# A change to a kernel

A Trainium2 kernel in Tile. Each change is traced through the code before it is run; then its result is given, and at the end why.

## The inputs

From the reference program:

~~~python
D_MODEL = 1024
BATCH = 1
SEQ = 512
DEPTH = 2
RW_HEADS = 8
RW_HEAD_DIM = 64
RW_WIDTH = RW_HEADS * RW_HEAD_DIM
RW_DECAY_LORA = 64
RW_ICLR_LORA = 64
RW_GATE_LORA = 128
RW_COLS = 3 * RW_WIDTH + RW_DECAY_LORA + RW_ICLR_LORA + RW_GATE_LORA
RW_GN_EPS = 64e-5
DA_HEADS = 4
DA_HEAD_DIM = 64
DA_WIDTH = DA_HEADS * 2 * DA_HEAD_DIM
DA_COLS = 3 * DA_WIDTH
DA_BLOCK = 128
GD_HEADS = 4
GD_HEAD_DIM = 128
GD_WIDTH = GD_HEADS * GD_HEAD_DIM
GD_CONV = 4
GD_CHUNK = 64
GD_COLS = 3 * GD_WIDTH + 2 * GD_HEADS + GD_WIDTH
N_BRANCH = 3
BRANCH_WIDTH = 512
GATE_COLS = N_BRANCH * D_MODEL
IN_COLS = RW_COLS + DA_COLS + GD_COLS + GATE_COLS
D_FF = 2816
ALPHA = (2.0 * DEPTH) ** 0.25
BETA = (8.0 * DEPTH) ** -0.25
kernel_name = "hybrid_rwkv7_diffattn_gdn_macaron_deepnorm"
F32 = jnp.float32
~~~

## The kernel

This version passes the check below. Parts that the changes do not touch are left out, as marked.

~~~python
import math
from collections import deque
from contextlib import ExitStack
import concourse.bass as bass
import concourse.tile as tile
from concourse import mybir
from concourse._compat import with_exitstack
F32 = mybir.dt.float32
F32R = mybir.dt.float32r
I32 = mybir.dt.int32
ACTF = mybir.ActivationFunctionType
ALU = mybir.AluOpType
AX = mybir.AxisListType
D = 1024
T = 512
NT = T // 128
KD = D // 128
DEPTH = 2
DFF = 2816
NF = DFF // 128
RWW = 512
RW_COLS = 1792
# ... lines 23 to 25 left out
ALPHA = (2.0 * DEPTH) ** 0.25
LN_EPS = 1e-5
GN_EPS = 64e-5
GROUPS = [(0, 6), (6, 12), (12, 18), (18, 22)]
EARLY = 3
ORDER = []
for _c in "RDRDRRDGGDGG":
    _n = "RDG".index(_c)
    ORDER.append((_n, sum(n == _n for n, _ in ORDER)))
UNIT_COLS = [lambda h: [128 * c for c in (h, 4 + h, 8 + h)],
             lambda h: [DA0 + 128 * c for c in (h, 4 + h, 8 + h)],
             lambda h: [GD0 + 128 * c for c in (4 + h, h, 8 + h)] + [GD0 + 1544 + 128 * h]]
EWF = 3
AB = 1
AHEAD = 2
LOADED = 1
BLK = 8 * (16 * 128 + 16)
WIDTH = 4
CAP = 1300.0
PJB = 3
T2B = 50
WRB = 4
WPB = 3
class Queue:
    def __init__(self, eng, cost, est):
        self.eng, self.cost, self.est, self.t = eng, cost, est, 0.0
        self.last, self.inorder = None, False
    def __getattr__(self, op):
        f = getattr(self.eng, op)
        def call(*args, **kw):
            r = f(*args, **kw)
            self.est.log(self, op, args, kw)
            self.order(r.ins)
            return r
        return call
    def order(self, ins):
        if self.inorder and self.last is not None:
            self.est.tc.add_manual_dep(ins, self.last.name, mybir.DependencyInfo(
                mybir.DependencyClass.NoSync, mybir.DependencyReason.DATA), reason="order")
        self.last = ins
class Estimate:
    WAIT = 120.0
    def __init__(self, tc):
        nc = tc.nc
        self.tc = tc
        q = lambda eng, cost: Queue(eng, cost, self)
        self.nc, self.ready, self.stage = nc, {}, 0.0
        self.tensor = q(nc.tensor, self.c_pe)
        self.vector = q(nc.vector, lambda op, n, k: 70 + n * (0.52 if op in ("tensor_scalar", "tensor_copy") else 1.04))
        self.scalar = q(nc.scalar, self.c_act)
        self.gpsimd = q(nc.gpsimd, lambda op, n, k: 600 + 150 * n if k.get("op") == ALU.pow else 150 + 2.1 * n)
        self.sync = q(nc.sync, None)
        self.pe = self.tensor
        self.queues = (self.tensor, self.vector, self.scalar, self.gpsimd)
    @staticmethod
    def free(ap):
        n = 1
        for d in ap.shape[1:]:
            n *= d
        return n
    def c_pe(self, op, n, k):
        m = k["out"].shape[0]
        if op == "transpose":
            return 107
        if k["rhs"].dtype == F32R:
            return n / 2.4 / (1 if m > 32 else 4)
        return max(107, n / 0.6) / (1 if m > 64 else 1.7 if m > 32 else 2.7)
    def c_act(self, op, n, k):
        return 80 + n / 1.2 + (94 if any(hasattr(k.get(x), "tensor") for x in ("scale", "bias")) else 0)
# ... lines 95 to 111 left out
class Net:
    def __init__(self, ctx, tc, a):
# ... lines 114 to 117 left out
        pool = lambda name, bufs, **k: ctx.enter_context(tc.tile_pool(name=name, bufs=bufs, **k))
# ... lines 119 to 121 left out
        self.wp = pool("wp", WPB)
        self.t2p = pool("t2", T2B)
        self.smp = pool("sm", 2)
        self.prm = pool("prm", 1)
        self.ps = pool("ps", 8 - PJB, space=bass.MemoryType.PSUM)
        self.consts()
    def t2(self, shape=(128, 512), dt=F32, name="t2"):
        return self.t2p.tile(list(shape), dt, tag="t2", name=name)
    def psum(self, shape=(128, 512), name="ps"):
        return self.ps.tile(list(shape), F32, tag="ps", name=name)
    def sm(self, n, name, bufs=None):
        return self.smp.tile([128, n], F32, tag=name, name=name, bufs=bufs)
    def m128(self, name):
        return self.smp.tile([128, 128], F32, tag="m", name=name, bufs=12)
    def mm(self, out, lhsT, rhs, **kw):
        return self.nc.tensor.matmul(out, lhsT, rhs, **kw)
    def tr(self, out, in_, ident):
        return self.nc.tensor.transpose(out, in_, ident)
    def consts(self):
        nc, c = self.nc, self.const
        P = 128
        self.ones = c.tile([P, P], F32, name="ones")
        nc.gpsimd.memset(self.ones, 1.0)
        self.ident = c.tile([P, P], F32, name="ident")
        nc.gpsimd.affine_select(out=self.ident, in_=self.ones, pattern=[[-1, P]], compare_op=ALU.is_equal,
                                fill=0.0, base=0, channel_multiplier=1)
        self.eps_t = {}
        self.wlast = None
    def more_consts(self):
        nc, c = self.nc, self.const
        P = 128
        def tri(name, sign, base):
            m = c.tile([P, P], F32, name=name)
            nc.gpsimd.affine_select(out=m, in_=self.ones, pattern=[[-sign, P]], compare_op=ALU.is_ge,
                                    fill=0.0, base=base, channel_multiplier=sign)
            return m
        self.m_gt = tri("m_gt", 1, -1)
        self.m_le = tri("m_le", -1, 0)
        self.r_gt, self.r_le = (c.tile([P, P], F32R, name=n) for n in ("r_gt", "r_le"))
        nc.gpsimd.tensor_copy(out=self.r_gt, in_=self.m_gt)
        nc.gpsimd.tensor_copy(out=self.r_le, in_=self.m_le)
        self.r_id = c.tile([P, P], F32R, name="r_id")
        nc.gpsimd.tensor_copy(out=self.r_id, in_=self.ident)
        self.neg = c.tile([P, 2, 2, P], F32R, name="neg")
# ... lines 166 to 169 left out
        def pair(name, src, r0):
            m = c.tile([P, P], F32, name=name)
            nc.gpsimd.tensor_copy(out=m, in_=src)
            nc.gpsimd.memset(m[r0:r0 + 64, 64 - r0:128 - r0], 0.0)
            return m
        self.b_gt = pair("b_gt", self.m_gt, 64)
        self.m3 = c.tile([P, 3, 64], F32, name="m3")
# ... lines 177 to 181 left out
        self.bd = c.tile([P, P], F32, name="bd")
# ... lines 183 to 185 left out
        b, nb = 16, P // 32
        self.lev = c.tile([P, P], F32, name="lev")
# ... lines 188 to 197 left out
        for _ in range(3):
# ... lines 199 to 203 left out
        self.ndist = c.tile([P, 512], F32, name="ndist")
# ... lines 205 to 208 left out
        self.mhalf = c.tile([P, 16], F32, name="mhalf")
        nc.gpsimd.memset(self.mhalf, -0.5)
    def bc(self, m, n):
        return m[:, None, :].to_broadcast([128, n, m.shape[-1]])
# ... lines 213 to 225 left out
    def w(self):
        self.ahead(AHEAD + 1)
        return self.ready.popleft()
    def ahead(self, n, split=True):
        while self.plan and len(self.ready) + len(self.raw) < n + LOADED:
            self.raw.append(self.load(*self.plan.popleft()))
        while split and self.raw and len(self.ready) < n:
            self.ready.append(self.parts(*self.raw.popleft()))
    def load(self, src, nk):
        raw = self.wrp.tile([128, 1024], F32, tag="wr", name="wr")[:, 0:nk * src.shape[1]]
        self.nc.sync.dma_start(out=raw.rearrange("p (k c) -> p k c", k=nk), in_=src.rearrange("(k p) c -> p k c", p=128))
        return raw, nk
    def parts(self, raw, nk, early=False):
        nc = self.nc
        n = raw.shape[-1]
        if n == 32 * KD:
            raw = raw.rearrange("p (k c) -> p k c", k=nk)[:, :, 0:8]
            w = self.wp.tile([128, 1024], F32R, tag="wh", name="wab")[:, 0:16 * KD].rearrange("p (k c) -> p k c", k=nk)
# ... lines 244 to 248 left out
        else:
            hi, lo = ([self.wp.tile([128, 1024], F32R, tag=t, name=t)[:, 0:n]] for t in ("wh", "wl"))
# ... lines 251 to 256 left out
    def plan_col(self, wd, c0):
        (self.plan if self.nearly >= EARLY else self.first).append((wd[:, c0:c0 + 128], 8))
        self.nearly += 1
    def plan_out(self, wd, k0, n):
        for half in range(2):
            for kp in range(0, n, 2):
                self.plan.append((wd[(k0 + kp) * 128:(k0 + kp + 2) * 128, 512 * half:512 * half + 512], 2))
    def plan_ffn(self, w_in, w_out):
        self.nearly = 0
        for g0, g1 in GROUPS:
            for j in range(g0, g1):
                self.plan_col(w_in, 128 * j)
                self.plan_col(w_in, DFF + 128 * j)
            self.plan_out(w_out, g0, g1 - g0)
# ... lines 271 to 286 left out
    def mm3(self, out, lh, rh, first, last):
        nc = self.nc
        self.mm(out, lh[0], rh[0], start=first, stop=False)
        self.mm(out, lh[0], rh[1], start=False, stop=False)
        self.mm(out, lh[1], rh[0], start=False, stop=last)
    def split(self, src, name):
        nc = self.nc
        hi = self.t2(dt=F32R, name=name + "h")
        lo = self.t2(dt=F32R, name=name + "l")
        nc.scalar.copy(out=hi, in_=src)
        nc.vector.tensor_tensor(out=lo, in0=src, in1=hi.bitcast(F32), op=ALU.subtract)
        return hi, lo
    HALF = (slice(0, 64), slice(64, 128))
    def halves(self, src, out, scale=1.0):
        nc = self.nc
        for h in range(2):
            a, b = self.HALF[h], self.HALF[1 - h]
            nc.scalar.activation(out=out[h][a], in_=src[a], func=ACTF.Copy, scale=scale)
            nc.vector.scalar_tensor_tensor(out=out[h][b], in0=src[a], scalar=scale, in1=out[h][a].bitcast(F32),
                                           op0=ALU.mult, op1=ALU.subtract)
        return out
    def twice(self, src, name):
        nc = self.nc
        hi = [self.t2(dt=F32R, name=name) for _ in range(2)]
        lo = self.t2(dt=F32R, name=name)
        for h in range(2):
            a, b = self.HALF[h], self.HALF[1 - h]
            nc.scalar.copy(out=hi[h][a], in_=src[a])
            nc.scalar.copy(out=hi[h][b], in_=src[a])
            nc.vector.tensor_tensor(out=lo[a], in0=src[a], in1=hi[h][a].bitcast(F32), op=ALU.subtract)
        return hi, lo
    def mm64(self, out, l, r, h, cl, cr):
        a = self.HALF[h]
        self.mm(out, l[h][:, cl], r[0][h][:, cr], start=True, stop=False)
        self.mm(out, l[h][a, cl], r[1][a, cr], start=False, stop=True)
    def load_lnp(self, g, b):
        t = []
        for s in (g, b):
            for j in range(2):
                r = self.t2(name="lnp")
                self.nc.sync.dma_start(out=r, in_=s[None, 512 * j:512 * j + 512].to_broadcast([128, 512]))
                t.append(r)
        return t
# ... lines 330 to 336 left out
        rs = self.sm(2, "lnrs")
# ... lines 338 to 352 left out
    def new_xT(self):
        self.xTh = self.xp.tile([128, KD, T], F32R, tag="xTh", name="xTh")
        self.xTl = self.xp.tile([128, KD, T], F32R, tag="xTl", name="xTl")
    def transpose_x(self, tt, xt):
        nc = self.nc
        for j in range(2):
            p = self.psum(name="xtp")
            for k in range(4):
                self.tr(p[:, 128 * k:128 * k + 128], xt[j][:, 128 * k:128 * k + 128], self.ident)
            pv = p.rearrange("p (k t) -> p k t", k=4)
            hi = self.xTh[:, 4 * j:4 * j + 4, 128 * tt:128 * tt + 128]
            lo = self.xTl[:, 4 * j:4 * j + 4, 128 * tt:128 * tt + 128]
            nc.scalar.copy(out=hi, in_=pv)
            nc.vector.tensor_tensor(out=lo, in0=pv, in1=hi.bitcast(F32), op=ALU.subtract)
    def proj(self, name="pj"):
        if self.early:
            return self.early.popleft()
        wc = self.w()
        p = self.ps.tile([128, 512], F32, tag="pj", name=name, bufs=PJB)
        for k in range(KD):
            self.mm3(p, (wc[0][k], wc[1][k]), (self.xTh[:, k, :], self.xTl[:, k, :]), k == 0, k == KD - 1)
            if k % 2:
                yield
        return p
    def early_w(self):
        self.ew = [self.parts(*self.load(*self.first.popleft()), early=True) for _ in range(min(EARLY, len(self.first)))]
    def early_proj(self, half):
        s = slice(256 * half, 256 * half + 256)
        for i, wc in enumerate(self.ew):
            if half == 0:
                self.early.append(self.ps.tile([128, 512], F32, tag="pj", name="pe", bufs=PJB))
            for k in range(KD):
                self.mm3(self.early[i][:, s], (wc[0][k], wc[1][k]), (self.xTh[:, k, s], self.xTl[:, k, s]),
                         k == 0, k == KD - 1)
            yield
    def early_all(self, ready):
        g = self.early_proj(0)
        for tt in (2, 3):
            next(g)
            self.transpose_x(tt, ready[tt])
        self.ahead(AHEAD)
        for h in (g, self.early_proj(1)):
            for _ in h:
                pass
        self.ew = []
    @staticmethod
    def last(gen):
        while True:
            try:
                next(gen)
            except StopIteration as e:
                return e.value
    def evict(self, ps, scale, acc, tt, half):
        nc = self.nc
        if acc[tt][half] is None:
            xs = self.t2(name="x")
            nc.sync.dma_start(out=xs, in_=self.res[128 * tt:128 * tt + 128, 512 * half:512 * half + 512])
            acc[tt][half] = xs
        xs = acc[tt][half]
        nc.vector.scalar_tensor_tensor(out=xs, in0=ps, scalar=scale, in1=xs, op0=ALU.mult, op1=ALU.add)
# ... lines 413 to 425 left out
    def last_w(self):
        self.ahead(2)
        w = [[self.ready.popleft() for _ in range(2)]]
        self.ahead(2, False)
        w.append([self.parts(*self.raw.popleft(), early=True) for _ in range(2)])
        return w
# ... lines 432 to 441 left out
        for tt in range(NT):
# ... lines 443 to 483 left out
        def load(tt):
            for j in range(2):
                self.nc.sync.dma_start(out=xt[tt][j], in_=x[128 * tt:128 * tt + 128, 512 * j:512 * j + 512])
# ... lines 487 to 492 left out
        for tt in (2, 3):
# ... lines 494 to 496 left out
        for _ in range(5):
            self.mm(p[:, 0:128], self.ident, self.ident, start=True, stop=True)
        for tt in range(2):
# ... lines 500 to 504 left out
    def params(self, l):
# ... lines 506 to 509 left out
        def put(name, ap):
            nonlocal r
            n = ap.shape[0]
            nc.sync.dma_start(out=rows[r:r + n, :], in_=ap)
            col[name] = r
            r += n
# ... lines 516 to 525 left out
        pt = self.prm.tile([128, 128], F32, tag="pt", name="pt")
        nc.vector.tensor_copy(out=pt, in_=p)
        P = {k: (lambda c0: (lambda j=0: pt[:, c0 + j:c0 + j + 1]))(c) for k, c in col.items()}
        dv = self.prm.tile([128, 32], F32, tag="dv", name="dv")
        dcol = {}
        n = 0
        def derive(name, src, cnt, s1, s2):
            nonlocal n
            c = col[src]
            nc.vector.tensor_scalar(out=dv[:, n:n + cnt], in0=pt[:, c:c + cnt], scalar1=s1, scalar2=s2,
                                    op0=ALU.mult, op1=ALU.add)
            P[name] = (lambda c0: (lambda j=0: dv[:, c0 + j:c0 + j + 1]))(n)
            n += cnt
# ... lines 539 to 552 left out
        self.lora = self.halves(lora, [self.prm.tile([128, RWW], F32R, tag=f"lora{e}", name="lora") for e in range(2)])
        self.gup = [self.prm.tile([128, RWW], F32R, tag=f"gup{e}", name="gup") for e in range(2)]
        nc.scalar.copy(out=self.gup[0], in_=gup)
# ... lines 556 to 560 left out
        ls = self.prm.tile([128, 3], F32, tag="ls", name="ls")
# ... lines 562 to 566 left out
        self.dtb = self.prm.tile([128, 4], F32, tag="dtb", name="dtb")
        self.nea = self.prm.tile([128, 4], F32, tag="nea", name="nea")
# ... lines 569 to 572 left out
    def inverse(self, Ls, whole):
        nc = self.nc
        n = len(Ls)
        r4 = lambda t: t.rearrange("p (n i) -> p n i", n=4)
# ... lines 577 to 582 left out
        B = self.t2((128, 2, 16, 16), name="LX")
# ... lines 584 to 593 left out
        for i in range(15):
            if i % 4 == 3:
                yield
            if i == 7:
                for L in Ls:
                    mLs.append(self.t2(name="imL"))
                    nc.gpsimd.tensor_tensor(out=r4(mLs[-1]), in0=r4(L), in1=self.bc(self.lev, 4), op=ALU.mult)
            m = 15 - i
            t = Tb[:, 0:m * (i + 1)].rearrange("p (a b) -> p a b", a=m)
            nc.vector.tensor_tensor(out=t, in0=Lb[:, i + 1:16, i:i + 1].to_broadcast([32 * n, m, i + 1]),
                                    in1=Xb[:, i:i + 1, 0:i + 1].to_broadcast([32 * n, m, i + 1]), op=ALU.mult)
            nc.vector.tensor_tensor(out=Xb[:, i + 1:16, 0:i + 1], in0=Xb[:, i + 1:16, 0:i + 1], in1=t, op=ALU.subtract)
        nc.sync.dma_start(out=diag(Xd), in_=Xb)
        yield
        X = [self.t2(name="iX") for _ in Ls]
        for e in range(n):
            nc.sync.dma_start(out=r4(X[e]), in_=full(Xd, e))
        yield
        Z = [self.t2(name="iZ") for _ in Ls]
        for e in range(n):
            nc.vector.transpose(out=Z[e], in_=X[e])
        for e in range(n):
            mL = mLs[e]
            p = self.psum(name="ip")
            for b in range(4):
                self.mm(blk(p, b), blk(mL, b), blk(Z[e], b), start=True, stop=True)
            nc.scalar.copy(out=mL, in_=p)
            yield
            pz = self.psum(name="ip")
# ... lines 623 to 625 left out
            nc.vector.transpose(out=X[e], in_=Z[e])
            yield
        for w, at in ((32, (0, 64)),) + (((64, (0,)),) if whole else ()):
            for e in range(n):
                L4, X4, Z4 = r4(Ls[e]), r4(X[e]), r4(Z[e])
                pt = self.t2((128, 4, w), name="ipt")
                ps = []
                for a in at:
                    p = self.psum((128, 4, w), name="ip")
                    for b in range(4):
                        self.mm(p[a:a + w, b, :], L4[a + w:a + 2 * w, b, a:a + w], Z4[a + w:a + 2 * w, b, a + w:a + 2 * w],
                                start=True, stop=True)
                    nc.scalar.copy(out=pt[a:a + w], in_=p[a:a + w])
                yield
                for a in at:
                    p = self.psum((128, 4, w), name="ip")
                    for b in range(4):
                        self.mm(p[a:a + w, b, :], X4[a:a + w, b, a:a + w], pt[a:a + w, b, :], start=True, stop=True)
                    nc.vector.tensor_scalar(out=Z4[a:a + w, :, a + w:a + 2 * w], in0=p[a:a + w], scalar1=-1.0,
                                            scalar2=None, op0=ALU.mult)
                if whole and w == 32:
                    p = self.psum((128, 4, w), name="ip")
                    for b in range(4):
                        self.mm(p[w:2 * w, b, :], pt[0:w, b, :], X4[0:w, b, 0:w], start=True, stop=True)
                    nc.scalar.activation(out=X4[w:2 * w, :, 0:w], in_=p[w:2 * w], func=ACTF.Copy, scale=-1.0)
                yield
        return Z
    def shift(self, p, j):
        nc = self.nc
        t = self.t2(name="sh")
        nc.scalar.activation(out=t, in_=p, func=ACTF.Identity, scale=self.P["omu"](j))
        nc.vector.scalar_tensor_tensor(out=t[:, 1:T], in0=p[:, 0:T - 1], scalar=self.P["mu"](j), in1=t[:, 1:T],
                                       op0=ALU.mult, op1=ALU.add)
        return t
    def rw_col(self, j):
        return self.shift((yield from self.proj()), j)
    def rw_lora(self):
        nc = self.nc
        t = yield from self.rw_col(12)
        nc.scalar.activation(out=t[0:64, :], in_=t[0:64, :], func=ACTF.Tanh)
        self.wdad = self.twice(t, "wdad")
        t = yield from self.rw_col(13)
        nc.scalar.activation(out=t, in_=t, func=ACTF.Tanh, scale=0.5)
        nc.vector.tensor_scalar(out=t, in0=t, scalar1=0.5, scalar2=0.5, op0=ALU.mult, op1=ALU.add)
        self.gd = self.split(t, "gd")
    def tok4(self, src, name):
        p = self.psum(name="tk")
        for tt in range(NT):
            self.tr(p[:, 128 * tt:128 * tt + 128], src[:, 128 * tt:128 * tt + 128], self.ident)
        t = self.t2((128, 4, 128), name=name)
        self.nc.scalar.copy(out=t.rearrange("p a b -> p (a b)"), in_=p)
        return t
    def rw_pair(self, j, r, k, v):
        nc, P, t2 = self.nc, self.P, self.t2
        TT = nc.vector.tensor_tensor
        STT = nc.vector.scalar_tensor_tensor
        cw = -math.exp(-0.5) / 2
        cs = slice(128 * j, 128 * j + 128)
        c8 = lambda t: t.rearrange("p (c i) -> p c i", c=8)
        hv = lambda t, h: t[:, 256 * h:256 * h + 256].rearrange("p (t i) -> p t i", t=2)
# ... lines 686 to 692 left out
        AR = quad("AR")
# ... lines 694 to 696 left out
        for tt in range(NT):
# ... lines 698 to 700 left out
        G = t2(name="G")
# ... lines 702 to 705 left out
        VU, KB = ([t2((128, 4, 128), name=n) for _ in range(2)] for n in ("VU", "KB"))
        p = self.psum((128, 4, 128), "pv2")
        for tt in range(NT):
# ... lines 709 to 717 left out
        E = lw
        nc.scalar.activation(out=E, in_=G, func=ACTF.Exp)
        nc.scalar.activation(out=G, in_=G, func=ACTF.Exp, scale=-1.0)
        Ef = self.sm(8, "Ef", bufs=4)
        nc.gpsimd.tensor_copy(out=Ef, in_=c8(E)[:, :, 63])
        n2 = self.sm(8, "n2", bufs=4)
        nn2 = self.sm(8, "nn2", bufs=4)
        nc.vector.tensor_reduce(out=n2, in_=c8(sq), axis=AX.X, op=ALU.add)
        nc.vector.tensor_scalar(out=n2, in0=n2, scalar1=1e-6, scalar2=None, op0=ALU.add)
        nc.vector.reciprocal(out=n2, in_=n2)
        nc.vector.tensor_scalar(out=nn2, in0=n2, scalar1=-1.0, scalar2=None, op0=ALU.mult)
        be = t2(name="be")
        for h in range(2):
            STT(out=hv(be, h), in0=hv(ta, h), scalar=1.0, in1=AR[h][:, :, 0, :], op0=ALU.add, op1=ALU.mult)
        STT(out=be, in0=be, scalar=0.5, in1=G, op0=ALU.mult, op1=ALU.mult)
        nc.scalar.activation(out=ta, in_=ta, func=ACTF.Identity, scale=P["hka"](j), bias=P["oka"](j))
        TT(out=k, in0=k, in1=ta, op=ALU.mult)
        STT(out=sq, in0=r, scalar=P["r_k"](j), in1=k, op0=ALU.mult, op1=ALU.mult)
        kap = k
        nc.gpsimd.tensor_tensor(out=kap, in0=k, in1=G, op=ALU.mult)
        for h in range(2):
            TT(out=c4(AR[h][:, :, 0, :])[:, :, :, 1:64], in0=c4(AR[h][:, :, 0, :])[:, :, :, 1:64],
               in1=c4(hv(E, h))[:, :, :, 0:63], op=ALU.mult)
            nc.gpsimd.tensor_tensor(out=AR[h][:, :, 1, :], in0=hv(r, h), in1=hv(E, h), op=ALU.mult)
        yield
        pb = self.psum(name="pb")
        self.mm(pb, self.bd, sq, start=True, stop=True)
        bv = v
        TT(out=bv, in0=v, in1=pb, op=ALU.mult)
        Z = []
        for e in range(2):
            rs = slice(64 * e, 64 * e + 64)
            p = self.psum((128, 4, 128), "pL")
            L = t2((128, 4, 128), name="L")
            for tt in range(NT):
                self.mm(p[:, tt, :], AR[tt // 2][rs, tt % 2, 0, :], be[rs, 128 * tt:128 * tt + 128], start=True, stop=True)
                STT(out=L[:, tt, :], in0=p[:, tt, :], scalar=n2[:, 2 * tt + e:2 * tt + e + 1], in1=self.b_gt,
                    op0=ALU.mult, op1=ALU.mult)
            Z.append(L.rearrange("p a b -> p (a b)"))
            yield
        inv = self.inverse(Z, False)
        next(inv)
        yield
        p = self.psum((128, 4, 128), "pk")
        for tt in range(NT):
            self.tr(p[:, tt, :], kap[:, 128 * tt:128 * tt + 128], self.ident)
        for q in range(2):
            qs = slice(64 * q, 64 * q + 64)
            nc.scalar.copy(out=KB[q][qs], in_=p[qs])
        p = self.psum((128, 4, 128), "pb")
        self.mm(p[64:128, 0, :], be[:, 0:64], self.ident, start=True, stop=True)
        for tt in range(1, NT):
            self.tr(p[:, tt, :], be[:, 128 * tt - 64:128 * tt + 64], self.ident)
        nc.scalar.copy(out=KB[0][64:128], in_=p[64:128])
        nc.scalar.copy(out=KB[1][0:64, 0:3], in_=p[0:64, 1:4])
        Z = yield from inv
        S = None
        Y = t2((128, 4, 128), name="Y")
        for tt in range(NT):
            h, tp = tt // 2, tt % 2
            M = t2((128, 2, 3, 64), name="M")
            for e in range(2):
                rs = slice(64 * e, 64 * e + 64)
                pM = self.psum((128, 3, 64), "pM")
                for q in range(2):
                    c = slice(128 * tt + 64 * q, 128 * tt + 64 * q + 64)
                    qs = slice(64 * q, 64 * q + 64)
                    os = slice(64 - 64 * q, 128 - 64 * q)
                    self.mm(pM[qs, 0:2 + q:1 + q, :], kap[rs, c], AR[h][rs, tp, :, qs], start=True, stop=True)
                    self.mm(pM[os, 1 + q, :], be[rs, c], AR[h][rs, tp, 1, qs], start=True, stop=True)
                TT(out=M[:, e], in0=pM, in1=self.m3, op=ALU.mult)
            yield
            R = self.smp.tile([128, 2, 2, 64], F32, tag="R", name="R", bufs=3)
            nb = nn2[:, 2 * tt:2 * tt + 2][:, :, None].to_broadcast([128, 2, 64])
            p = self.psum((128, 2, 64), "pMV")
            for e in range(2):
                for q in range(2):
                    qs = slice(64 * q, 64 * q + 64)
                    self.mm(p[qs, e, :], M[qs, e, 0, :], VU[q][qs, tt, 64 * e:64 * e + 64], start=True, stop=True)
            TT(out=R[:, :, 0, :], in0=p, in1=nb, op=ALU.mult)
            p = self.psum((128, 2, 64), "paT")
            self.tr(p.rearrange("p e i -> p (e i)"), AR[h][:, tp, 0, :], self.ident)
            TT(out=R[:, :, 1, :], in0=p, in1=nb, op=ALU.mult)
            yield
            p = self.psum((128, 128), "pW")
            for e in range(2):
                self.mm(p[64 * e:64 * e + 64, :], R[:, e, 1, :], Z[e][:, 128 * tt:128 * tt + 128], start=True, stop=True)
            W = self.m128("W")
            nc.scalar.copy(out=W, in_=p)
            yield
            Ss = []
            for q in range(2):
                c = 2 * tt + q
                qs = slice(64 * q, 64 * q + 64)
                os = slice(64 - 64 * q, 128 - 64 * q)
                Ss.append(S)
                pU = self.psum((128, 128), "pU")
                for e in range(2):
                    self.mm(pU[os, 64 * e:64 * e + 64], Z[e][:, 64 * c:64 * c + 64], R[:, e, 0, :],
                            start=e == 0, stop=c == 0, skip_group_check=True)
                if c > 0:
                    self.mm(pU[os, :], W[:, qs], S, start=False, stop=True, skip_group_check=True)
                nc.scalar.copy(out=VU[q][os, tt, :], in_=pU[os, :])
                yield
                if c < 7:
                    pS = self.psum((128, 128), "pS")
                    self.mm(pS, KB[q][:, tt, :], VU[q][:, tt, :], start=True, stop=True)
                    Sn = self.smp.tile([128, 128], F32, tag="S", name="S", bufs=8)
                    src = pS
                    if c > 0:
                        src = Sn
                        TT(out=Sn, in0=pS, in1=S, op=ALU.add)
                    S = Sn
                    STT(out=S, in0=src, scalar=Ef[:, c:c + 1], in1=self.bd, op0=ALU.mult, op1=ALU.mult)
                if q == 0:
                    yield
            pY = self.psum((128, 128), "pY")
            for q in range(2):
                qs = slice(64 * q, 64 * q + 64)
                for e in range(2):
                    self.mm(pY[qs, 64 * e:64 * e + 64], M[:, e, 1 + q, :], VU[q][:, tt, 64 * e:64 * e + 64],
                            start=e == 0, stop=Ss[q] is None, skip_group_check=True)
                if Ss[q] is not None:
                    self.mm(pY[qs, :], AR[h][:, tp, 1, qs], Ss[q], start=False, stop=True, skip_group_check=True)
            nc.scalar.copy(out=Y[:, tt, :], in_=pY)
        yield
        st = self.sm(16, "gn")
        Yg = Y.rearrange("p t (e i) -> p (t e) i", e=2)
        b64 = lambda t: t[:, :, None].to_broadcast([128, 8, 64])
        nc.vector.tensor_reduce(out=st[:, 0:8], in_=Yg, axis=AX.X, op=ALU.add)
        nc.vector.tensor_scalar(out=st[:, 0:8], in0=st[:, 0:8], scalar1=1.0 / 64, scalar2=None, op0=ALU.mult)
        TT(out=Yg, in0=Yg, in1=b64(st[:, 0:8]), op=ALU.subtract)
        sq = t2((128, 8, 64), name="ysq")
        nc.scalar.activation(out=sq, in_=Yg, func=ACTF.Square)
# ... lines 852 to 854 left out
        yield
        TT(out=Yg, in0=Yg, in1=b64(st[:, 8:16]), op=ALU.mult)
        yield
        p = self.psum(name="pyT")
        for tt in range(NT):
            self.tr(p[:, 128 * tt:128 * tt + 128], Y[:, tt, :], self.ident)
        pg = self.psum(name="pgl")
        self.mm3(pg, [t[:, cs] for t in self.gup], self.gd, True, True)
        y = t2(name="y")
        nc.scalar.activation(out=y, in_=p, func=ACTF.Identity, scale=P["ln_g"](j), bias=P["ln_b"](j))
        TT(out=y, in0=y, in1=bv, op=ALU.add)
        TT(out=y, in0=y, in1=pg, op=ALU.mult)
        self.ys[0][j] = y
    def gdn_ab(self):
        nc = self.nc
        w = self.w()
        p = self.ps.tile([128, 512], F32, tag="pj", name="pab", bufs=PJB)
        for k in range(KD):
            self.mm(p[0:16, :], w[k], self.xTh[:, k, :], start=k == 0, stop=False)
            self.mm(p[0:16, :], w[k], self.xTl[:, k, :], start=False, stop=k == KD - 1)
            if k % 4 == 3:
                yield
        ab = self.t2((128, 512), name="ab")[0:16]
        nc.scalar.copy(out=ab, in_=p[0:16])
        self.active.append([3, self.gdn_scalars(ab), 0.0])
    def gdn_scalars(self, ab):
# ... lines 881 to 883 left out
        for tt in range(NT):
# ... lines 885 to 888 left out
        sm = lambda n: self.prm.tile([128, 4, 4], F32, tag=n, name=n)
        V = nc.vector
# ... lines 891 to 910 left out
        gh = self.prm.tile([128, 4, 4], F32R, tag="gh", name="gh")
# ... lines 912 to 920 left out
        self.eG = self.prm.tile([128, 3, 16], F32, tag="eG", name="eG")
        nc.scalar.activation(out=self.eG, in_=p3, func=ACTF.Exp)
    def gdn_conv(self, ct):
        nc, P, t2 = self.nc, self.P, self.t2
        STT = nc.vector.scalar_tensor_tensor
# ... lines 926 to 933 left out
        STT(out=t, in0=t, scalar=1.0, in1=c, op0=ALU.add, op1=ALU.mult)
        return t
    def gdn_z(self):
        p = yield from self.proj("pz")
        sz = self.t2(name="sz")
        self.nc.scalar.activation(out=sz, in_=p, func=ACTF.Tanh, scale=0.5)
        self.nc.vector.scalar_tensor_tensor(out=sz, in0=sz, scalar=1.0, in1=p, op0=ALU.add, op1=ALU.mult)
        return sz
    def gdn_head(self, h, k, q, v, sz):
        nc, P, t2 = self.nc, self.P, self.t2
        TT = nc.vector.tensor_tensor
        STT = nc.vector.scalar_tensor_tensor
        KQ = [k, q]
# ... lines 947 to 962 left out
        TT(out=bs, in0=nrm[:, 0:4], in1=self.beta[:, :, h], op=ALU.mult)
        TT(out=bn2, in0=bs, in1=nrm[:, 0:4], op=ALU.mult)
        TT(out=kws, in0=bn2, in1=eG[:, 0, :], op=ALU.mult)
# ... lines 966 to 968 left out
        L = t2((128, 4, 128), name="gL")
        iT = t2((128, 4, 128), name="giT")
        for tp in range(2):
# ... lines 972 to 997 left out
        Z, = yield from self.inverse([L.rearrange("p a b -> p (a b)")], True)
        S = None
        O = t2((128, 4, 128), name="gO")
        for tt in range(NT):
            s = slice(128 * tt, 128 * tt + 128)
            z = Z[:, s]
            rv = self.m128("rv")
            nc.vector.tensor_scalar(out=rv, in0=Vt[:, tt, :], scalar1=bs[:, tt:tt + 1], scalar2=0.5,
                                    op0=ALU.mult, op1=ALU.mult)
            if tt > 0:
                rk = self.m128("rk")
                nc.vector.tensor_scalar(out=rk, in0=Kt[:, tt, :], scalar1=kws[:, tt:tt + 1], scalar2=-1.0,
                                        op0=ALU.mult, op1=ALU.mult)
                yield
                pw = self.psum((128, 128), "pgw")
                self.mm(pw, rk, z, start=True, stop=True)
                nw = self.m128("nw")
                nc.scalar.copy(out=nw, in_=pw)
            yield
            pv = self.psum((128, 128), "pv")
            self.mm(pv, z, rv, start=True, stop=tt == 0)
            if tt > 0:
                self.mm(pv, nw, S, start=False, stop=True)
            vn = self.m128("vn")
            nc.vector.tensor_copy(out=vn, in_=pv)
            if tt < NT - 1:
                kd = self.m128("kd")
                nc.vector.tensor_scalar(out=kd, in0=Kt[:, tt, :], scalar1=eG[:, 1, tt:tt + 1], scalar2=None, op0=ALU.mult)
            yield
            Sp = S
            if tt < NT - 1:
                pS = self.psum((128, 128), "pgS")
                self.mm(pS, kd, vn, start=True, stop=True)
                Sn = self.smp.tile([128, 128], F32, tag="S", name="gS", bufs=8)
                if tt > 0:
                    STT(out=Sn, in0=S, scalar=eG[:, 2, tt:tt + 1], in1=pS, op0=ALU.mult, op1=ALU.add)
                else:
                    nc.vector.tensor_copy(out=Sn, in_=pS)
                S = Sn
            o = O[:, tt, :]
            po = self.psum((128, 2, 128), "po")
            self.mm(po[:, 0, :], iT[:, tt, :], vn, start=True, stop=True)
            if tt > 0:
                self.mm(po[:, 1, :], KQ[1][:, s], Sp, start=True, stop=True)
                nc.scalar.activation(out=o, in_=po[:, 1, :], func=ACTF.Identity, scale=eG[:, 0, tt:tt + 1])
                TT(out=o, in0=o, in1=po[:, 0, :], op=ALU.add)
            else:
                nc.scalar.copy(out=o, in_=po[:, 0, :])
            sq = self.m128("gosq")
            nc.scalar.activation(out=sq, in_=o, func=ACTF.Square, scale=nqs[:, tt:tt + 1], accum_out=ss[:, tt:tt + 1])
        self.rsqrt(ss, ss, 1.0 / 128, 1e-6, 4)
        TT(out=ss, in0=ss, in1=nqs, op=ALU.mult)
        p = yield from self.norm_T(O, ss)
        y = t2(name="y")
        STT(out=y, in0=p, scalar=P["hgng"](), in1=sz, op0=ALU.mult, op1=ALU.mult)
        self.ys[2][h] = y
    def norm_T(self, O, rs):
        nc = self.nc
        for tt in range(NT):
            nc.vector.tensor_scalar(out=O[:, tt, :], in0=O[:, tt, :], scalar1=rs[:, tt:tt + 1], scalar2=None, op0=ALU.mult)
        yield
        p = self.psum(name="pyT")
        for tt in range(NT):
            self.tr(p[:, 128 * tt:128 * tt + 128], O[:, tt, :], self.ident)
        return p
    def da_col(self, ct):
        p = yield from self.proj()
        if ct < 4:
            return self.halves(p, [self.t2(dt=F32R, name="dq") for _ in range(2)], 2.0 ** (2 * ct - 1))
        if ct < 8:
            return self.twice(p, "dk")
        t = self.t2(name="dv")
        self.nc.scalar.copy(out=t, in_=p)
        return t
    def da_head(self, h, q, k, v):
        nc, P, t2 = self.nc, self.P, self.t2
        STT = nc.vector.scalar_tensor_tensor
        v = self.tok4(v, "dv")
        slope = 2.0 ** (-2 * (h + 1))
        O = t2((128, 4, 128), name="dO")
        rs = self.sm(4, "drs")
# ... lines 1079 to 1119 left out
    def merge(self, n, merged):
        nc = self.nc
        ys = self.prep(n)
        for dt in range(KD):
# ... lines 1124 to 1134 left out
            pb = self.ps.tile([128, 512], F32, tag="pj", name="pbr", bufs=PJB)
# ... lines 1136 to 1149 left out
    def prep(self, n):
        if n not in self.yps:
            self.finish(n)
            self.yps[n] = [self.split(self.ys[n][i], "ys") for i in range(4)]
        return self.yps[n]
    def main(self, merged):
        yield from self.rw_lora()
        for i, (n, h) in enumerate(ORDER):
            if i == AB:
                yield from self.gdn_ab()
            yield from self.unit(n, h)
        for n in range(3):
            yield from self.merge(n, merged)
# ... lines 1163 to 1177 left out
    def finish(self, n):
        while any(it[0] == n for it in self.active):
            self.pump(True)
    def pump(self, force=False):
        it = next((it for it in self.active if it[2] <= self.est.pe.t), None)
        if it is None:
# ... lines 1184 to 1193 left out
    def interleave(self, main):
        for _ in main:
            t = self.est.pe.t + CAP
            while self.est.pe.t < t and self.pump():
                pass
    def mix(self, l):
        self.active, self.ys, self.yps, merged = [], [{}, {}, {}], {}, []
        self.interleave(self.main(merged))
        acc = [[None, None] for _ in range(NT)]
        self.out_acc(merged[0:4], 0.5 / ALPHA, acc)
        self.out_last(merged[4:8], 0.5 / ALPHA, acc, self.a["ln2_g"][l], self.a["ln2_b"][l])
# ... lines 1205 to 1218 left out
_INS = ["x", "ffn1_w_in", "ffn1_w_out", "ln1_g", "ln1_b", "mix_w_in", "rw_shift_mu", "rw_w0", "rw_w_up", "rw_a0",
# ... lines 1220 to 1222 left out
def kernel(**inputs):
# ... lines 1224 to 1228 left out
    for name in _INS:
        v = _np.ascontiguousarray(inputs[name])
        arrays[f"in_{name}_dram"] = v
        aps[name] = nc.dram_tensor(f"in_{name}_dram", v.shape, mybir.dt.from_np(v.dtype), kind="ExternalInput").ap()
    out = nc.dram_tensor("out_0_dram", (1, T, D), F32, kind="ExternalOutput").ap()
# ... lines 1234 to 1238 left out
~~~

## The check

Each version is built for the chip and then run in the instruction-level simulator with its race detector on. The run must end, and the outputs must be finite and agree with the reference within bounds. A version can fail by a data race, a semaphore race, a deadlock, NaN or inf, wrong values, a read of memory that it has not written, or a refusal by the build. The simulator fills memory that was never written with NaN and refuses most reads of bytes that still belong to an earlier tile. Tile gives a tile its slot at its first write; tiles of one tag take their slots in the order in which the code first writes them, while other ready work may be reordered; a deadlock over slots is found when the kernel is built.

## Change 1, to the kernel above

~~~diff
--- before.py
+++ after.py
@@ -626,17 +626,19 @@
             nc.vector.transpose(out=X[e], in_=Z[e])
             yield
         for w, at in ((32, (0, 64)),) + (((64, (0,)),) if whole else ()):
+            pts = []
             for e in range(n):
-                L4, X4, Z4 = r4(Ls[e]), r4(X[e]), r4(Z[e])
-                pt = self.t2((128, 4, w), name="ipt")
-                ps = []
+                L4, Z4 = r4(Ls[e]), r4(Z[e])
+                pts.append(self.t2((128, 4, w), name="ipt"))
                 for a in at:
                     p = self.psum((128, 4, w), name="ip")
                     for b in range(4):
                         self.mm(p[a:a + w, b, :], L4[a + w:a + 2 * w, b, a:a + w], Z4[a + w:a + 2 * w, b, a + w:a + 2 * w],
                                 start=True, stop=True)
-                    nc.scalar.copy(out=pt[a:a + w], in_=p[a:a + w])
-                yield
+                    nc.scalar.copy(out=pts[e][a:a + w], in_=p[a:a + w])
+            yield
+            for e in range(n):
+                X4, Z4, pt = r4(X[e]), r4(Z[e]), pts[e]
                 for a in at:
                     p = self.psum((128, 4, w), name="ip")
                     for b in range(4):
@@ -648,7 +650,7 @@
                     for b in range(4):
                         self.mm(p[w:2 * w, b, :], pt[0:w, b, :], X4[0:w, b, 0:w], start=True, stop=True)
                     nc.scalar.activation(out=X4[w:2 * w, :, 0:w], in_=p[w:2 * w], func=ACTF.Copy, scale=-1.0)
-                yield
+            yield
         return Z
     def shift(self, p, j):
         nc = self.nc
@@ -744,20 +746,53 @@
         self.mm(pb, self.bd, sq, start=True, stop=True)
         bv = v
         TT(out=bv, in0=v, in1=pb, op=ALU.mult)
-        Z = []
+        Ls = [t2((128, 4, 128), name="L") for _ in range(2)]
+        ps = [self.psum((128, 4, 128), "pL") for _ in range(2)]
+        for tt in range(NT):
+            for e in range(2):
+                rs = slice(64 * e, 64 * e + 64)
+                self.mm(ps[e][:, tt, :], AR[tt // 2][rs, tt % 2, 0, :], be[rs, 128 * tt:128 * tt + 128], start=True, stop=True)
         for e in range(2):
-            rs = slice(64 * e, 64 * e + 64)
-            p = self.psum((128, 4, 128), "pL")
-            L = t2((128, 4, 128), name="L")
             for tt in range(NT):
-                self.mm(p[:, tt, :], AR[tt // 2][rs, tt % 2, 0, :], be[rs, 128 * tt:128 * tt + 128], start=True, stop=True)
-                STT(out=L[:, tt, :], in0=p[:, tt, :], scalar=n2[:, 2 * tt + e:2 * tt + e + 1], in1=self.b_gt,
+                STT(out=Ls[e][:, tt, :], in0=ps[e][:, tt, :], scalar=n2[:, 2 * tt + e:2 * tt + e + 1], in1=self.b_gt,
                     op0=ALU.mult, op1=ALU.mult)
-            Z.append(L.rearrange("p a b -> p (a b)"))
-            yield
-        inv = self.inverse(Z, False)
+        yield
+        inv = self.inverse([L.rearrange("p a b -> p (a b)") for L in Ls], False)
         next(inv)
         yield
+        Ms = []
+        for tt in range(NT):
+            h, tp = tt // 2, tt % 2
+            p = self.psum((128, 2, 3, 64), "pM")
+            for e in range(2):
+                rs = slice(64 * e, 64 * e + 64)
+                for q in range(2):
+                    c = slice(128 * tt + 64 * q, 128 * tt + 64 * q + 64)
+                    qs = slice(64 * q, 64 * q + 64)
+                    os = slice(64 - 64 * q, 128 - 64 * q)
+                    self.mm(p[qs, e, 0:2 + q:1 + q, :], kap[rs, c], AR[h][rs, tp, :, qs], start=True, stop=True)
+                    self.mm(p[os, e, 1 + q, :], be[rs, c], AR[h][rs, tp, 1, qs], start=True, stop=True)
+            M = t2((128, 2, 3, 64), name="M")
+            TT(out=M, in0=p, in1=self.m3[:, None, :, :].to_broadcast([128, 2, 3, 64]), op=ALU.mult)
+            Ms.append(M)
+            if tt == 1:
+                yield
+        yield
+        nb = nn2[:, :, None].to_broadcast([128, 8, 64])
+        R = [t2((128, 4, 2, 64), name="R") for _ in range(2)]
+        R8 = [t.rearrange("p t e i -> p (t e) i") for t in R]
+        p = self.psum((128, 4, 2, 64), "pMV")
+        for tt in range(NT):
+            for e in range(2):
+                for q in range(2):
+                    qs = slice(64 * q, 64 * q + 64)
+                    self.mm(p[qs, tt, e, :], Ms[tt][qs, e, 0, :], VU[q][qs, tt, 64 * e:64 * e + 64], start=True, stop=True)
+        TT(out=R8[0], in0=p.rearrange("p t e i -> p (t e) i"), in1=nb, op=ALU.mult)
+        yield
+        p = self.psum((128, 4, 128), "paT")
+        for tt in range(NT):
+            self.tr(p[:, tt, :], AR[tt // 2][:, tt % 2, 0, :], self.ident)
+        TT(out=R8[1], in0=p.rearrange("p t (e i) -> p (t e) i", e=2), in1=nb, op=ALU.mult)
         p = self.psum((128, 4, 128), "pk")
         for tt in range(NT):
             self.tr(p[:, tt, :], kap[:, 128 * tt:128 * tt + 128], self.ident)
@@ -765,81 +800,65 @@
             qs = slice(64 * q, 64 * q + 64)
             nc.scalar.copy(out=KB[q][qs], in_=p[qs])
         p = self.psum((128, 4, 128), "pb")
-        self.mm(p[64:128, 0, :], be[:, 0:64], self.ident, start=True, stop=True)
         for tt in range(1, NT):
             self.tr(p[:, tt, :], be[:, 128 * tt - 64:128 * tt + 64], self.ident)
+        self.mm(p[64:128, 0, :], be[:, 0:64], self.ident, start=True, stop=True)
         nc.scalar.copy(out=KB[0][64:128], in_=p[64:128])
         nc.scalar.copy(out=KB[1][0:64, 0:3], in_=p[0:64, 1:4])
         Z = yield from inv
-        S = None
-        Y = t2((128, 4, 128), name="Y")
-        for tt in range(NT):
-            h, tp = tt // 2, tt % 2
-            M = t2((128, 2, 3, 64), name="M")
+        W, U0 = t2((128, 4, 128), name="W"), t2((128, 4, 128), name="U0")
+        p = self.psum((128, 4, 128), "pW")
+        for tt in range(NT):
             for e in range(2):
-                rs = slice(64 * e, 64 * e + 64)
-                pM = self.psum((128, 3, 64), "pM")
-                for q in range(2):
-                    c = slice(128 * tt + 64 * q, 128 * tt + 64 * q + 64)
-                    qs = slice(64 * q, 64 * q + 64)
-                    os = slice(64 - 64 * q, 128 - 64 * q)
-                    self.mm(pM[qs, 0:2 + q:1 + q, :], kap[rs, c], AR[h][rs, tp, :, qs], start=True, stop=True)
-                    self.mm(pM[os, 1 + q, :], be[rs, c], AR[h][rs, tp, 1, qs], start=True, stop=True)
-                TT(out=M[:, e], in0=pM, in1=self.m3, op=ALU.mult)
-            yield
-            R = self.smp.tile([128, 2, 2, 64], F32, tag="R", name="R", bufs=3)
-            nb = nn2[:, 2 * tt:2 * tt + 2][:, :, None].to_broadcast([128, 2, 64])
-            p = self.psum((128, 2, 64), "pMV")
+                self.mm(p[64 * e:64 * e + 64, tt, :], R[1][:, tt, e, :], Z[e][:, 128 * tt:128 * tt + 128], start=True, stop=True)
+        for q in range(2):
+            nc.scalar.copy(out=W[:, :, 64 - 64 * q:128 - 64 * q], in_=p[:, :, 64 * q:64 * q + 64])
+        p = self.psum((128, 4, 128), "pU0")
+        for tt in range(NT):
             for e in range(2):
                 for q in range(2):
-                    qs = slice(64 * q, 64 * q + 64)
-                    self.mm(p[qs, e, :], M[qs, e, 0, :], VU[q][qs, tt, 64 * e:64 * e + 64], start=True, stop=True)
-            TT(out=R[:, :, 0, :], in0=p, in1=nb, op=ALU.mult)
-            p = self.psum((128, 2, 64), "paT")
-            self.tr(p.rearrange("p e i -> p (e i)"), AR[h][:, tp, 0, :], self.ident)
-            TT(out=R[:, :, 1, :], in0=p, in1=nb, op=ALU.mult)
-            yield
-            p = self.psum((128, 128), "pW")
-            for e in range(2):
-                self.mm(p[64 * e:64 * e + 64, :], R[:, e, 1, :], Z[e][:, 128 * tt:128 * tt + 128], start=True, stop=True)
-            W = self.m128("W")
-            nc.scalar.copy(out=W, in_=p)
-            yield
-            Ss = []
-            for q in range(2):
-                c = 2 * tt + q
-                qs = slice(64 * q, 64 * q + 64)
-                os = slice(64 - 64 * q, 128 - 64 * q)
-                Ss.append(S)
+                    c = 2 * tt + q
+                    self.mm(p[64 - 64 * q:128 - 64 * q, tt, 64 * e:64 * e + 64], Z[e][:, 64 * c:64 * c + 64], R[0][:, tt, e, :],
+                            start=True, stop=True)
+        nc.scalar.copy(out=U0, in_=p)
+        yield
+        Sh = [t2((128, 4, 128), name="S") for _ in range(2)]
+        Ss = [None]
+        for c in range(8):
+            tt, q = c // 2, c % 2
+            os = slice(64 - 64 * q, 128 - 64 * q)
+            S = Ss[c]
+            if c > 0:
                 pU = self.psum((128, 128), "pU")
-                for e in range(2):
-                    self.mm(pU[os, 64 * e:64 * e + 64], Z[e][:, 64 * c:64 * c + 64], R[:, e, 0, :],
-                            start=e == 0, stop=c == 0, skip_group_check=True)
+                self.mm(pU, W[:, tt, :], S, start=True, stop=True)
+                TT(out=VU[q][os, tt, :], in0=pU[os, :], in1=U0[os, tt, :], op=ALU.add)
+            else:
+                nc.scalar.copy(out=VU[q][os, tt, :], in_=U0[os, tt, :])
+            yield
+            if c < 7:
+                pS = self.psum((128, 128), "pS")
+                self.mm(pS, KB[q][:, tt, :], VU[q][:, tt, :], start=True, stop=True)
+                Sn = Sh[c // 4][:, c % 4, :]
+                src = pS
                 if c > 0:
-                    self.mm(pU[os, :], W[:, qs], S, start=False, stop=True, skip_group_check=True)
-                nc.scalar.copy(out=VU[q][os, tt, :], in_=pU[os, :])
+                    src = Sn
+                    TT(out=Sn, in0=pS, in1=S, op=ALU.add)
+                STT(out=Sn, in0=src, scalar=Ef[:, c:c + 1], in1=self.bd, op0=ALU.mult, op1=ALU.mult)
+                Ss.append(Sn)
                 yield
-                if c < 7:
-                    pS = self.psum((128, 128), "pS")
-                    self.mm(pS, KB[q][:, tt, :], VU[q][:, tt, :], start=True, stop=True)
-                    Sn = self.smp.tile([128, 128], F32, tag="S", name="S", bufs=8)
-                    src = pS
-                    if c > 0:
-                        src = Sn
-                        TT(out=Sn, in0=pS, in1=S, op=ALU.add)
-                    S = Sn
-                    STT(out=S, in0=src, scalar=Ef[:, c:c + 1], in1=self.bd, op0=ALU.mult, op1=ALU.mult)
-                if q == 0:
-                    yield
-            pY = self.psum((128, 128), "pY")
+        Y = t2((128, 4, 128), name="Y")
+        pY = self.psum((128, 4, 128), "pY")
+        for tt in range(NT):
+            h, tp = tt // 2, tt % 2
             for q in range(2):
                 qs = slice(64 * q, 64 * q + 64)
+                S = Ss[2 * tt + q]
                 for e in range(2):
-                    self.mm(pY[qs, 64 * e:64 * e + 64], M[:, e, 1 + q, :], VU[q][:, tt, 64 * e:64 * e + 64],
-                            start=e == 0, stop=Ss[q] is None, skip_group_check=True)
-                if Ss[q] is not None:
-                    self.mm(pY[qs, :], AR[h][:, tp, 1, qs], Ss[q], start=False, stop=True, skip_group_check=True)
-            nc.scalar.copy(out=Y[:, tt, :], in_=pY)
+                    self.mm(pY[qs, tt, 64 * e:64 * e + 64], Ms[tt][:, e, 1 + q, :], VU[q][:, tt, 64 * e:64 * e + 64],
+                            start=e == 0, stop=S is None, skip_group_check=True)
+                if S is not None:
+                    self.mm(pY[qs, tt, :], AR[h][:, tp, 1, qs], S, start=False, stop=True, skip_group_check=True)
+        nc.scalar.copy(out=Y, in_=pY)
         yield
         st = self.sm(16, "gn")
         Yg = Y.rearrange("p t (e i) -> p (t e) i", e=2)
~~~

### Trace

1. The diff, hunk by hunk.
- `inverse`, last stage: the `e` loop is split in two. `pts` holds one `ipt` tile (tag `t2`) per `e`, and with n=2 the yields are halved.
- `rw_pair`, `pL`: two `L` tiles and two `pL` banks (tag `ps`) are open together.
- `pM`: one bank per `tt` of shape (128, 2, 3, 64) replaces one bank per `e`. Four `M` tiles are kept in `Ms`.
- `pMV`, `paT`: one full bank each. `R` becomes two `t2` tiles instead of tag `R`.
- `pb`: the lone matmul moves after the three transposes.
- `W`, `U0`: `t2` tiles filled from one bank each, with the halves of `W` exchanged.
- State loop: `Sh` is two `t2` tiles, `pU` is written whole, and `VU` gets `pU + U0`.
- `pY`: one bank for all `tt`, with a single copy to `Y`.

2. `inverse`. With n=2 and w=32, the first pass writes `pts[e][a:a + w]` for a=0 and 64, and the second reads the same rows under `pt = pts[e]`. Does the second pass for e=0 damage what the first needs for e=1? It writes `Z4` and `X4` of its own `e` only. With n=1 and `whole`, w=64 starts after the w=32 pass has written `Z4` and `X4`, as before. Every `a` has its own bank. This closes.

3. `pL`. Row slices 0:64 and 64:128 now alternate, for e=0 and e=1. Do two row tiles meet in a bank? `ps[e][:, tt, :]` gives each row tile its own bank of 4·128·4 = 2048 bytes. Two live tiles of tag `ps` fit in 8-3 = 5 slots, and both are read before the yield. First writes run `ps[0]`, `ps[1]`, and for SBUF `Ls[0]`, `Ls[1]`. This closes.

4. `pM`, size and coverage. The bank takes 2·3·64·4 = 1536 bytes. For q=0, partitions 0:64 receive indices 0 and 1, and 64:128 receive index 1. For q=1, partitions 64:128 receive indices 0 and 2, and 0:64 receive index 2. All 384 columns are written before the `TT`. The mask `self.m3[:, None, :, :]` has three free dimensions, as the `c4` operands already have, and only one input is in PSUM.

5. `pM`, row tiles. The operands are `kap[rs, c]` and `be[rs, c]` with `rs = slice(64 * e, 64 * e + 64)`: rows 0–63 for e=0 and rows 64–127 for e=1. The output tile is now taken outside the `e` loop. At tt=0 the queue holds:
- e=0, q=0: rows 0–63 to p[0:64], then to p[64:128].
- e=0, q=1: rows 0–63 to p[64:128], then to p[0:64, 0, 2].
- e=1, q=0: rows 64–127 to p[0:64, 1, 0:2], then to p[64:128, 1, 1].
- e=1, q=1: rows 64–127 again, to both halves.

The fourth matmul (row tile 0, column tile 0) is followed directly by the fifth (row tile 64, column tile 0). Both write the same bank in quadrants 0 and 1. Does anything hold the fifth until the fourth is done? The columns are disjoint, so no data dependence exists, and both are on TensorE. The Trainium skill, "PSUM — Partial Sum Buffer", states that different row tiles may not access one bank at the same time, that software must synchronise them, and that two such writes in one bank and quadrant raise a collision, or give silently wrong sums when narrow. Matmuls start and finish in queue order, but the skill's "TensorE: Matmul & The Clock Gate" shows those on different row groups starting about 4 ns apart, so that order does not prevent overlap. These are 128 and 64 columns wide. Tile gives two TensorE instructions queue order only and leaves this case to separate PSUM tiles. The removed code had `pM = self.psum((128, 3, 64), "pM")` inside the `e` loop, which gave that separation. The conflict stays open and recurs at tt=1, 2 and 3.

6. `pMV`. Row tile `qs` writes column tile `qs`, so q=0 and q=1 use different quadrants: no conflict. `VU[q][qs]` is now read earlier; its filling lies in partly omitted lines before `E = lw`, and no removed line writes those rows. `nn2` index 2·tt+e matches "(t e)" in `R8`. `paT` columns (e i) match too.

7. `pb`. The matmul and transposes all use K=128. Partitions 0:64 of index 0 are not written, and the copies read only `p[64:128]` and `p[0:64, 1:4]`. This closes.

8. `W` and `U0`. For q=0, `W[:, :, 64:128]` takes p columns 0:64; for q=1, `W[:, :, 0:64]` takes 64:128. So `pU[os]` belongs to chunk q: partitions 64:128 at c=2, 4, 6. `U0[os, tt]` uses the same `Z` and `R` as the old accumulation, with K=128. At c=1, VU = W·S + U0, matching the old sum. c=0 copies `U0`; c=7 makes no state. `Sh` is used at indices 0..3, then 0..2, and each `Sn` is written before `Ss[c]` is read.

9. `pY`. Could `start=e == 0` in a later group spoil an earlier one? It clears bits over the bank in its two quadrants, not data. Within a group, e=1 finds clear bits and overwrites, then the `S` matmul adds over both. Each group is issued whole before the next one on the same quadrants, and its inputs become available in the order of c. K is 128 throughout. The values hold.

10. Slots. `Ms` (4) and `R` (2) live across the inverse, then `W`, `U0` and two `Sh` join. `T2B` stays 50, so the pool's size is unchanged, and tag `R` leaves `smp`. Whether up to four interleaved units fit in 50 slots depends on `pump`, `unit` and other partly omitted code. The total cannot be formed, so a deadlock is possible but not shown.

11. Weighing. The algebra and coverage survive, so wrong values from indexing are not expected. The shown fault is the merged `pM` bank: row tiles 0 and 64 write the same quadrants back to back with no ordering, in every `rw_pair`. Slot exhaustion ranks below it, as only possible. The forecast is a PSUM conflict reported as a data race, with some doubt whether the detector tracks row tiles.

Verdict before the run: it fails with a data race (chance of passing: 30 in 100).

### Result

The version deadlocked.

~~~text
DeadlockException: Deadlock detected!
Tile AR_4441 (needed by I-4443, InstActivation from kernel.py::56) is waiting for a slot of tag 't2' of pool 't2' (bufs=50); all of that tag's slots are held by AR_3108, AR_3109, AR_3726, AR_3727, KB_3748, KB_3749, L_3856, L_3857, M_3420, M_3431, M_3480, M_3491, M_4062, M_4073, M_4103, M_4114, R_4125, R_4126, S_4088, S_4089, VU_3128, VU_3129, VU_3746, VU_3747, dO_4201, dk_3876, dk_3877, dk_3878, dq_3757, dq_3758, dsc_4415, dsc_4423, dv_4199, gdh_2990, gdl_2991, iX_4366, iX_4367, iZ_4389, iZ_4390, imL_4265, lw_4438, sh_3061, sh_3636, sh_4232, sh_4306, sh_4399, wdad_2976, wdad_2977, wdad_2978, y [cut]
Tile pj_5034 (needed by I-5035, InstMatmult from kernel.py::56) is waiting for a slot of tag 'pj' (without tag= or offset=, a tile's tag is its name) of pool 'ps' (bufs=3); all of that tag's slots are held by pj_4699, pj_4880, pj_4981.
Tile wh_5191 (needed by I-5193, InstTensorCopy from kernel.py::56) is waiting for a slot of tag 'wh' (without tag= or offset=, a tile's tag is its name) of pool 'wp' (bufs=3); all of that tag's slots are held by wh_4876, wh_4977, wh_5030.
Tile wr_5603 (needed by I-5604, InstDMACopy from kernel.py::56) is waiting for a slot of tag 'wr' (without tag= or offset=, a tile's tag is its name) of pool 'wr' (bufs=4); all of that tag's slots are held by wr_5028, wr_5189, wr_5281, wr_5438.
If the tiles on a line above must be live at the same time, raise bufs= for their tag or give some of them another tag.
  line 1253, in kernel: with tile.TileContext(nc) as tc:
~~~

## Trying a fix

Step 10 names this fault: `AR_4441` finds all 50 `t2` slots held, among them eight `M`, two `R` and two `S` tiles; the list is cut at `y`. A repair must reuse dead tiles and, `unit` being left out, likely admit fewer units through `WIDTH`.

~~~diff
--- before.py
+++ after.py
@@ -41,8 +41,8 @@
 LOADED = 1
 BLK = 8 * (16 * 128 + 16)
-WIDTH = 4
+WIDTH = 3
 CAP = 1300.0
 PJB = 3
-T2B = 50
+T2B = 51
 WRB = 4
 WPB = 3
@@ -761,5 +761,5 @@
         next(inv)
         yield
-        Ms = []
+        Ms = [t2((128, 4, 2, 64), name="M") for _ in range(3)]
         for tt in range(NT):
             h, tp = tt // 2, tt % 2
@@ -773,13 +773,11 @@
                     self.mm(p[qs, e, 0:2 + q:1 + q, :], kap[rs, c], AR[h][rs, tp, :, qs], start=True, stop=True)
                     self.mm(p[os, e, 1 + q, :], be[rs, c], AR[h][rs, tp, 1, qs], start=True, stop=True)
-            M = t2((128, 2, 3, 64), name="M")
-            TT(out=M, in0=p, in1=self.m3[:, None, :, :].to_broadcast([128, 2, 3, 64]), op=ALU.mult)
-            Ms.append(M)
+            for i in range(3):
+                TT(out=Ms[i][:, tt, :, :], in0=p[:, :, i, :], in1=self.bc(self.m3[:, i, :], 2), op=ALU.mult)
             if tt == 1:
                 yield
         yield
         nb = nn2[:, :, None].to_broadcast([128, 8, 64])
-        R = [t2((128, 4, 2, 64), name="R") for _ in range(2)]
-        R8 = [t.rearrange("p t e i -> p (t e) i") for t in R]
+        R = Ms[0]
         p = self.psum((128, 4, 2, 64), "pMV")
         for tt in range(NT):
@@ -787,11 +785,14 @@
                 for q in range(2):
                     qs = slice(64 * q, 64 * q + 64)
-                    self.mm(p[qs, tt, e, :], Ms[tt][qs, e, 0, :], VU[q][qs, tt, 64 * e:64 * e + 64], start=True, stop=True)
-        TT(out=R8[0], in0=p.rearrange("p t e i -> p (t e) i"), in1=nb, op=ALU.mult)
+                    self.mm(p[qs, tt, e, :], Ms[0][qs, tt, e, :], VU[q][qs, tt, 64 * e:64 * e + 64], start=True, stop=True)
+        TT(out=R.rearrange("p t e i -> p (t e) i"), in0=p.rearrange("p t e i -> p (t e) i"), in1=nb, op=ALU.mult)
         yield
         p = self.psum((128, 4, 128), "paT")
         for tt in range(NT):
             self.tr(p[:, tt, :], AR[tt // 2][:, tt % 2, 0, :], self.ident)
-        TT(out=R8[1], in0=p.rearrange("p t (e i) -> p (t e) i", e=2), in1=nb, op=ALU.mult)
+        for tt in range(NT):
+            TT(out=AR[tt // 2][:, tt % 2, 0, :].rearrange("p (e i) -> p e i", e=2),
+               in0=p[:, tt, :].rearrange("p (e i) -> p e i", e=2),
+               in1=nn2[:, 2 * tt:2 * tt + 2][:, :, None].to_broadcast([128, 2, 64]), op=ALU.mult)
         p = self.psum((128, 4, 128), "pk")
         for tt in range(NT):
@@ -807,9 +808,10 @@
         nc.scalar.copy(out=KB[1][0:64, 0:3], in_=p[0:64, 1:4])
         Z = yield from inv
-        W, U0 = t2((128, 4, 128), name="W"), t2((128, 4, 128), name="U0")
+        W, U0 = Ls[0], R.rearrange("p t e i -> p t (e i)")
         p = self.psum((128, 4, 128), "pW")
         for tt in range(NT):
             for e in range(2):
-                self.mm(p[64 * e:64 * e + 64, tt, :], R[1][:, tt, e, :], Z[e][:, 128 * tt:128 * tt + 128], start=True, stop=True)
+                self.mm(p[64 * e:64 * e + 64, tt, :], AR[tt // 2][:, tt % 2, 0, 64 * e:64 * e + 64],
+                        Z[e][:, 128 * tt:128 * tt + 128], start=True, stop=True)
         for q in range(2):
             nc.scalar.copy(out=W[:, :, 64 - 64 * q:128 - 64 * q], in_=p[:, :, 64 * q:64 * q + 64])
@@ -819,9 +821,9 @@
                 for q in range(2):
                     c = 2 * tt + q
-                    self.mm(p[64 - 64 * q:128 - 64 * q, tt, 64 * e:64 * e + 64], Z[e][:, 64 * c:64 * c + 64], R[0][:, tt, e, :],
+                    self.mm(p[64 - 64 * q:128 - 64 * q, tt, 64 * e:64 * e + 64], Z[e][:, 64 * c:64 * c + 64], R[:, tt, e, :],
                             start=True, stop=True)
         nc.scalar.copy(out=U0, in_=p)
         yield
-        Sh = [t2((128, 4, 128), name="S") for _ in range(2)]
+        Sh = [z.rearrange("p (a b) -> p a b", a=4) for z in Z]
         Ss = [None]
         for c in range(8):
@@ -847,5 +849,5 @@
                 Ss.append(Sn)
                 yield
-        Y = t2((128, 4, 128), name="Y")
+        Y = U0
         pY = self.psum((128, 4, 128), "pY")
         for tt in range(NT):
@@ -855,5 +857,5 @@
                 S = Ss[2 * tt + q]
                 for e in range(2):
-                    self.mm(pY[qs, tt, 64 * e:64 * e + 64], Ms[tt][:, e, 1 + q, :], VU[q][:, tt, 64 * e:64 * e + 64],
+                    self.mm(pY[qs, tt, 64 * e:64 * e + 64], Ms[1 + q][:, tt, e, :], VU[q][:, tt, 64 * e:64 * e + 64],
                             start=e == 0, stop=S is None, skip_group_check=True)
                 if S is not None:
~~~

Three `M` planes replace six `M` and `R` tiles; `W`, `U0`, the states and `Y` take over tiles already dead, so none of them waits for a slot. The removed `R` ring freed 3 KiB per partition, and slot 51 takes 2 KiB. `WIDTH` likely keeps a third pair from opening beside three live units. Three pairs in different phases may still come near 51, and the deadlock may have hidden a PSUM or value fault, so success is only somewhat likely. Chance of passing: 64 in 100.

The patched version failed with a data race.

~~~text
PsumBankConflict: PSUM bank conflict (core 0): PE WRITE(pM_3414) and the earlier PE WRITE(pM_3414) both use PSUM bank 3, partitions 0-31, and nothing orders them: the earlier instruction is PE instruction #2071 and engine PE is only synchronized with PE instructions through #2049. PSUM collision: two Tensor Engine matmuls from different row tiles (stationary operands at SBUF partitions 0 and 64, tiling mode 64x64) write the same PSUM bank quadrant (partitions 0-63 and 0-63) without ordering. The PE array runs different row tiles of one tiling mode concurrently; on trn2 this is NRT error 1004 (PSUM_COLLISION) at 4 or more fp32 columns per matmul and silently wrong sums at 1-2 columns. Order the two with a semaphore wait, or put them on different banks. (neuron-cc's scheduler fences such pairs, in a pass concourse does not run; Tile serializes the accesses to each PSUM bank.)
[cut]
~~~

### A second try, on top of the first

The first try cured the deadlock: the build now ends, and a fault that it hid shows. The printed part of the message, cut after its first report, names `pM_3414`, bank 3, partitions 0-31, and stationary operands at partitions 0 and 64. One `pM` bank per `tt` takes `kap[rs, c]` and `be[rs, c]` for both values of `e`, so rows 0-63 and then rows 64-127 write both halves of it, with only queue order between. The change set this off by taking `pM` outside the `e` loop, as step 5 foresaw. A repair must give each row tile its own bank. Indexing the bank by `tp` under a fixed `e` does that with four banks, as now. `pL` already separates `e`, `pMV` separates quadrants, and `pW`, `pU0` and `pY` contract all 128 rows.

~~~diff
--- before.py
+++ after.py
@@ -762,20 +762,19 @@
         yield
         Ms = [t2((128, 4, 2, 64), name="M") for _ in range(3)]
-        for tt in range(NT):
-            h, tp = tt // 2, tt % 2
-            p = self.psum((128, 2, 3, 64), "pM")
+        for h in range(2):
             for e in range(2):
                 rs = slice(64 * e, 64 * e + 64)
-                for q in range(2):
-                    c = slice(128 * tt + 64 * q, 128 * tt + 64 * q + 64)
-                    qs = slice(64 * q, 64 * q + 64)
-                    os = slice(64 - 64 * q, 128 - 64 * q)
-                    self.mm(p[qs, e, 0:2 + q:1 + q, :], kap[rs, c], AR[h][rs, tp, :, qs], start=True, stop=True)
-                    self.mm(p[os, e, 1 + q, :], be[rs, c], AR[h][rs, tp, 1, qs], start=True, stop=True)
-            for i in range(3):
-                TT(out=Ms[i][:, tt, :, :], in0=p[:, :, i, :], in1=self.bc(self.m3[:, i, :], 2), op=ALU.mult)
-            if tt == 1:
-                yield
-        yield
+                p = self.psum((128, 2, 3, 64), "pM")
+                for tp in range(2):
+                    tt = 2 * h + tp
+                    for q in range(2):
+                        c = slice(128 * tt + 64 * q, 128 * tt + 64 * q + 64)
+                        qs = slice(64 * q, 64 * q + 64)
+                        os = slice(64 - 64 * q, 128 - 64 * q)
+                        self.mm(p[qs, tp, 0:2 + q:1 + q, :], kap[rs, c], AR[h][rs, tp, :, qs], start=True, stop=True)
+                        self.mm(p[os, tp, 1 + q, :], be[rs, c], AR[h][rs, tp, 1, qs], start=True, stop=True)
+                for i in range(3):
+                    TT(out=Ms[i][:, 2 * h:2 * h + 2, e, :], in0=p[:, :, i, :], in1=self.bc(self.m3[:, i, :], 2), op=ALU.mult)
+            yield
         nb = nn2[:, :, None].to_broadcast([128, 8, 64])
         R = Ms[0]
~~~

Each `pM` bank now receives matmuls from a single row tile, so the reported pair is in different banks. The bank still takes 1536 bytes, all 384 columns on all partitions are written before the mask multiply, and the twelve multiplies and two yields remain. Two `pM` banks may be open, within the five slots of `ps`. The cut message could list another conflict, and values have not yet been compared, but the indices trace through. Chance of passing: 83 in 100.

The patched version passed the check.

The passing run confirms that separate `pM` banks per row tile end the collision, and the first try's run, which got past the build, shows that the deadlock was gone; nothing was run on a chip. Both faults are cured. `WIDTH = 3`, set on a guess at the left-out `unit`, likely gives up one interleaved unit. `WIDTH`, `T2B = 51` and the tile reuse were not run apart, so none is proven necessary, the first try's "must reuse dead tiles" included. Nor must each row tile have its own bank, as the second try says: the message also allows a semaphore wait between the two matmuls.

## Why change 1 failed

A tile takes its slot at its first write, as the check states, and the message shows a first write waiting for a slot. Before the change `R`, `W` and the states had rings in `smp`, and `M` served one `tt` at a time. The change moves the first three to tag `t2` and keeps four `M` of a pair at once, with `T2B` still 50.

The second fault falls under the rule that step 5 quotes. On TensorE, queue order is no protection between row tiles of one tiling mode writing one bank and quadrant, and Tile adds none between two such matmuls back to back in one PSUM tile. The old `pM`, taken inside the `e` loop, kept them in separate banks.

On a chip. The build stops while the instructions are being ordered, so no program exists and nothing reaches a chip.

The trace in hindsight. The forecast named the wrong fault for the version as first run. Step 10 named the right tiles, then closed with "The total cannot be formed". It said rightly that `T2B` stays 50, but did not set the added demand against it. A count of the tiles added per pair needed only printed lines: four `M` and two `R` across `inverse`, less `kap` and `be`, whose last readers now stand before `yield from inv`; later `W`, `U0` and two `Sh`. Step 10 already allowed for up to four interleaved units. It left out the second `ipt` tile that `pts` keeps, though no `ipt` is among the printed holders.

Step 11 ranked the shared `pM` bank above this. That conflict was real: it appeared once the build could end, and it showed that the detector tracks row tiles. Step 6 was right to close `pMV` on quadrants: the patched version keeps that layout and passed.

To carry over. When a change hoists per-iteration tiles ahead of a long generator, or moves tiles from one pool to a shared tag, count the added slots per unit, less those it frees earlier, and multiply by the units that can be in flight for an upper bound, since units in different phases hold different tiles. An unchanged `bufs` on that tag is then a reason for suspicion. A fault that stops the build can hide another that only a run shows.
